# A change to a kernel

A Trainium2 kernel in raw Bass. Each change is traced through the code before it is run; then its result is given, and at the end why.

## The inputs

From the reference program:

~~~python
D_MODEL = 1024
BATCH = 1
SEQ = 1024
DEPTH = 1
DEC_BATCH = 1
DEC_SEQ = 64
PAST_LEN = 2048
CHUNK = 64
D_SSM = 512
SSM_GROUP = 16
N_GROUPS = D_SSM // SSM_GROUP
N_STATE = 64
N_HEADS = 8
N_KV_HEADS = 2
HEAD_DIM = 64
D_ATTN = N_HEADS * HEAD_DIM
KV_GROUP = N_HEADS // N_KV_HEADS
ROPE_DIM = HEAD_DIM // 4
ROPE_THETA = 500000.0
IDX_HEADS = 8
IDX_DIM = 64
TOPK_KEYS = 256
Q_BLOCK = 64
N_EXPERTS = 64
MOE_TOPK = 6
D_EXPERT = 256
D_SHARED = 256
ROUTED_SCALE = 2.5
MOE_BLOCK = 128
LN_EPS = 1e-5
ALPHA = (2 * DEPTH) ** 0.25
BETA = (8 * DEPTH) ** -0.25
IN_WIDTHS = (D_SSM, D_ATTN, N_KV_HEADS * HEAD_DIM, N_KV_HEADS * HEAD_DIM,
             IDX_HEADS * IDX_DIM, IDX_DIM, IDX_HEADS, 2 * D_MODEL)
IN_SPLITS = tuple(int(s) for s in np.cumsum(IN_WIDTHS)[:-1])
D_IN = sum(IN_WIDTHS)
kernel_name = "hybrid_s5_dsa_moe_stream_step"
~~~

The reference program's inputs, by name, type and shape:

~~~text
x_prompt: float32 [1, 1024, 1024]
x_sample: float32 [1, 64, 1024]
cache_k: float32 [1, 1, 2048, 2, 64]
cache_v: float32 [1, 1, 2048, 2, 64]
cache_idx_k: float32 [1, 1, 2048, 64]
state_ssm_re: float32 [1, 1, 32, 64]
state_ssm_im: float32 [1, 1, 32, 64]
w_in: float32 [1, 1024, 3912]
ssm_a_re: float32 [1, 32, 64]
ssm_a_im: float32 [1, 32, 64]
ssm_log_dt: float32 [1, 32]
ssm_b_re: float32 [1, 32, 64, 16]
ssm_b_im: float32 [1, 32, 64, 16]
ssm_c_re: float32 [1, 32, 16, 64]
ssm_c_im: float32 [1, 32, 16, 64]
ssm_d: float32 [1, 512]
w_glu: float32 [1, 512, 2048]
w_attn_proj: float32 [1, 512, 1024]
w_out: float32 [1, 1024, 1024]
ln1_g: float32 [1, 1024]
ln1_b: float32 [1, 1024]
w_router: float32 [1, 1024, 64]
router_bias: float32 [1, 64]
w_exp_gu: float32 [1, 64, 1024, 512]
w_exp_down: float32 [1, 64, 256, 1024]
w_sh_gu: float32 [1, 1024, 512]
w_sh_down: float32 [1, 256, 1024]
ln2_g: float32 [1, 1024]
ln2_b: float32 [1, 1024]
~~~

## The kernel

This version passes the check below. Parts that the changes do not touch are left out, as marked.

~~~python
from contextlib import ExitStack
# ... lines 2 to 8 stand in the diff
SEQ, DEC, PAST = 1024, 64, 2048
T = SEQ + DEC
NT = 9
DK = DM // P
HD, NH, NKV = 64, 8, 2
DS, GC, NG, NS = 512, 16, 32, 64
GP = NG // 2
BL = 8
NJ, NJS = SEQ // BL, DEC // BL
UC = NJ + 1 + NJS
HC = UC + 1
TOPK = 256
NE, MK, DE = 64, 6, 256
EPS = 1e-5
ALPHA = 2.0 ** 0.25
ROUTED_SCALE = 2.5
HID = -1e30
TAKEN = -3e38
KEYS = SEQ + PAST + DEC
NB_MAX = (T * MK) // P + NE
NBP = NB_MAX + 2
ACC = T + P
TWO_PI = 6.283185307179586
ROUND = 12582912.0
def rows(i):
    return P if i < NT - 1 else DEC
def tok(i):
    return slice(i * P, i * P + rows(i))
def keys(i):
    return (0, P * (i + 1)) if i < NT - 1 else (SEQ, PAST + DEC)
def split(n, m):
    return [(a, min(m, n - a)) for a in range(0, n, m)]
MASK_AT = [sum(keys(j)[1] for j in range(i)) for i in range(NT)]
# ... lines 42 to 47 stand in the diff
    def take(self, key, reader, pool, n, value, signals):
        t = (self.turn.get(pool, 0) + n - 1) // n * n % len(pool)
        self.turn[pool] = t + n
        first = pool[t]
        before = [self.reader[b] for b in range(first, first + n)]
        self.at[key] = (first, self.fills[first:first + n])
        if value is None:
            value = self.counts[reader] = self.counts.get(reader, 0) + 1
        for b in range(first, first + n):
            self.reader[b] = (reader, value)
            self.fills[b] += signals
        return first, before
def layer_program(nc, a, out):
    banks = Banks()
    with ExitStack() as ctx:
        def sb(name, shape, dt=F32):
            return ctx.enter_context(nc.sbuf_tensor(name, shape, dt))
        def sem(name):
            return ctx.enter_context(nc.semaphore(name))
        def dram(name, shape, dt=F32):
            return nc.dram_tensor(name, shape, dt, kind="Internal").ap()
        kpad_d = dram("kpad_d", (NG, GC, 15 * GC))
        x1_d = dram("x1_d", (ACC, DM))
        acc_d = dram("acc_d", (ACC, DM))
        blk_d = dram("blk_d", (P, 1), I32)
        psum = ctx.enter_context(nc.psum_tensor("psum", [P, 8, 512], F32))
        arena = sb("arena", [P, 49792])
        def at(off, *shape):
            n = int(np.prod(shape))
            v = arena[:, off:off + n]
            if len(shape) == 1:
                return v
            names = "abcde"[:len(shape)]
            return v.rearrange(f"p ({' '.join(names)}) -> p {' '.join(names)}",
                               **{c: s for c, s in zip(names[1:], shape[1:])})
        xT = at(0, DK, T)
        x1T = xT
        mk = at(8704, MASK_W)
# ... lines 86 to 92 left out
        uT = at(R, NG, UC)
        hp = at(R + 4384, HC, 2, GP)
        u2 = at(32928, NG, BL, GC)
        u2s = at(37024, NG, BL, GC)
        ba = at(41120, 2, GP, BL, GC)
        bopT = at(45216, 2, GP, P)
        xin = [at(32928 + i * DM, DM) for i in range(NT - 1)] + [at(45216, DM)]
        kpad = at(41120, NG, 15, GC)[0:GC]
        cst = at(14848, 2, 2, P)
        u64 = at(32000, DS)
        w_i = at(32928, DK, 584)
        iqT = at(37600, 4, T - 2 * P)
        ikT = at(40928, KEYS)
        zi = at(44064, 2, 640)
        rel = at(45344, 4, 512)
        cikd = at(47392, 16, P)
        rtmp = at(49440, 4, 10, 8)
        y2 = at(32928, BL, DS)
        y2s = at(37024, BL, DS)
        yT = at(41120, 4, T)
        y64 = at(45472, DS)
        wgs = at(R, 2, 16, P)
        sg = at(R + 4096, 4, 384)
        w_q = at(34816, DK, 768)
        qT = at(41088, 4, T)
        zq = at(45440, 2, 768)
        kT = at(R, NKV, KEYS)
        v_tm = at(30400, 25, P)
        kdup = at(33600, 2, 256)
        ckd = at(46976, 4, 256)
# ... lines 123 to 129 stand in the diff
        w_o = at(R, DK, DM)
        xre = at(47104, 2, DM)
        x1 = at(34816, NT, DM)
        ln1 = at(44032, 2, DM)
        w_sg = at(8704, DK, 2 * DE)
        w_sd = at(32320, 2, DM)
        w_r = at(12800, DK, NE)
        hsh = at(13312, 2, DE)
        hst = at(48000, 4, P)
        gcol = sb("gcol", [P, 2])
        sb64 = sb("sb64", [P, NE])
        gsum = sb("gsum", [P, 2])
        hshT = at(13824, 2, DE)
        rk = at(14336, NT, NE)
        cnt = at(14912, 4, NE)
        oh = at(49152, MK, NE)
        oh2 = at(34368, MK, NE)
        ewg = [at(15424, DK, 2 * DE), at(21568, DK, 2 * DE)]
        ewd = [at(15424 + 4096, 2, DM), at(21568 + 4096, 2, DM)]
        xg = [at(0, DM), at(1024, DM)]
        xgT = [at(2048, DK, P), at(3072, DK, P)]
        yb = [at(4096, DM), at(5120, DM)]
        eh = at(6144, 4, DE)
        ehT = [at(7168, 2, P), at(7424, 2, P)]
        onehot = at(27712, 12, P + 2 * NBP)
        empty = at(49152, NBP)
        ln2 = at(10752, 2, DM)
        ident = sb("ident", [P, P])
        tri = sb("tri", [P, P])
        ones = sb("ones", [P, P])
        iota64 = sb("iota64", [P, P])
        rope = sb("rope", [P, NT, 2, 8])
        pst = sb("pst", [P, P])
        ldt = sb("ldt", [P, 2])
        carry = sb("carry", [1, 1])
        par = sb("par", [P, 5, GP])
        sm = sb("sm", [P, 16, GP])
        pw = sb("pw", [P, 2, 9, GP])
        a8 = sb("a8", [P, 2, 2, GP])
        sct = sb("sct", [P, 2, 2, GP])
        dsk = sb("dsk", [GC, NG])
        iws = sb("iws", [P, NT, 8])
        best = sb("best", [P, 8])
# ... lines 173 to 183 left out
        i8 = sb("i8", [P, 8], U32)
# ... lines 185 to 193 left out
        tid = [sb(f"tid{u}", [P, 1], I32) for u in range(2)]
        sid = [sb(f"sid{u}", [P, 1], I32) for u in range(2)]
        dump = sb("dump", [P, 1])
        bexp = sb("bexp", [P, 4])
        bexp_i = sb("bexp_i", [P, 1], I32)
        brow = sb("brow", [1, P], I32)
        npair = sb("npair", [1, 8])
        npair_i = sb("npair_i", [1, 8], I32)
        full = [sem(f"bank_full{b}") for b in range(8)]
        dve_step = sem("dve_step")
        pool_step = sem("pool_step")
        S = {}
        def s(name):
            if name not in S:
                S[name] = sem(name)
            return S[name]
# ... lines 210 to 217 left out
        def take_turned_probs(eng, move, n, q):
            i, _ = ATT[n]
# ... lines 220 to 229 left out
        score_keys = lambda i: [(i, a0, n0) for a0, n0 in split(keys(i)[1], 512)]
        X_PARTS = ((0, 1), (1, 2), (2, 5), (5, NT - 1), (NT - 1, NT))
        x_part = lambda i: next(f"x_loaded{a0}" for a0, a1 in X_PARTS if a0 <= i < a1)
        ATT = [(i, hp_) for i in range(NT) for hp_ in range(NH // 2)]
        key_tiles = lambda i: split(keys(i)[1], P)
        key_groups = lambda i: split(len(key_tiles(i)), 2)
        group_no = {}
        for n, (i, _) in enumerate(ATT):
# ... lines 238 to 242 left out
        step_no = {dc: m for m, dc in enumerate(STEPS)}
# ... lines 244 to 248 left out
        def ahead(n):
            return n - 2 if ATT[n][0] < NT - 1 else n - 1
        def probs_at(n):
            return pr[n % 3] if ATT[n][0] < NT - 1 else pr_s[n % 2]
        score_no = {}
        for i in CHOOSING:
# ... lines 255 to 258 left out
        def _(pe):
# ... lines 260 to 264 left out
            def filled(ins, key, j=0):
                ins.then_inc(full[banks.at[key][0] + j], 1)
# ... lines 267 to 351 left out
            def turn_index(i):
# ... lines 353 to 356 left out
                if i in CHOOSING:
# ... lines 358 to 361 left out
            def scores(i):
# ... lines 363 to 367 left out
                for _, c0, n in score_keys(i):
                    for h in range(NH):
                        b = claim(("s", i, c0, h), "rel_ready")
                        e = h % 2
                        filled(mm(psum[0:r, b, 0:n],
                                  iqT[e * 64:(e + 1) * 64, h // 2, (i - 2) * P:(i - 2) * P + r],
                                  ikT[e * 64:(e + 1) * 64, keys(i)[0] + c0:keys(i)[0] + c0 + n],
                                  start=True, stop=True), ("s", i, c0, h))
            for i in range(NT):
# ... lines 377 to 379 left out
                if i - 2 in CHOOSING:
# ... lines 381 to 411 left out
            b = claim("hst", "states_ready")
            for q in range(4):
                last = tr(psum[0:GP, b, q * P:(q + 1) * P], hp[:, (NJ, HC - 1)[q // 2], q % 2, :], ident[:])
            filled(last, "hst")
# ... lines 416 to 425 left out
            for d in range(DK):
                pe.wait_ge(s(f"wgs_loaded{d % 2}"), 48 * (d // 2 + 1))
                for c, (t0, n) in enumerate(TOK_CHUNKS):
# ... lines 429 to 471 left out
            def logits(n):
                i, hp_ = ATT[n]
# ... lines 474 to 478 left out
                for c0, m in split(keys(i)[1], 512):
                    for e in range(2):
                        b = claim(("l", n, c0, e), "masked", pool=LOGITS)
                        k0 = keys(i)[0] + c0
# ... lines 483 to 485 left out
            def turn_probs(n, q):
                i, _ = ATT[n]
# ... lines 488 to 498 left out
            def values(n, q):
                i, hp_ = ATT[n]
                r, nk = rows(i), keys(i)[1]
# ... lines 502 to 517 left out
            def sums(n):
                r, b = rows(ATT[n][0]), banks.at[("o", n // 2)][0]
                pe.wait_ge(s("rinv_ready"), n + 1)
                for e in range(2):
                    last = mm(psum[e * 64:(e + 1) * 64, b, (2 + n % 2) * P:(2 + n % 2) * P + r],
                              rinv[0:r, n % 4, e:e + 1].broadcast_to([r, HD]), ident[0:r, 0:r],
# ... lines 524 to 526 left out
            def attend(ns):
# ... lines 528 to 531 left out
                for m, (n, q) in enumerate(groups):
# ... lines 533 to 543 left out
            def gate_attention(steps):
                for d, c in steps:
# ... lines 546 to 548 left out
                    for key, w0, src, nk in (("ga", 0, xT, DK), ("ao", 8, aT, 4)):
                        if (key, d, c) in (("ao", *EARLY[0]), ("ao", *LATE[0])):
                            pe.wait_ge(s("aT_ready"), len(ATT if c == 2 else PROMPT) // 2)
# ... lines 552 to 583 left out
            def rank(i):
# ... lines 585 to 587 left out
                if i > 0:
                    pe.wait_ge(s("cum_ready"), i)
                    mm(psum[0:r, b, 0:NE], ones[:, 0:r], cum[:], start=True, stop=False)
# ... lines 591 to 629 left out
            for i in range(NT + 1):
                if 2 <= i < NT:
                    shared_up(i)
                if i == 0:
                    pe.wait_ge(s("cum_ready"), NT)
                    b = claim("cnt", "blocks_planned", 1, pool=SIX)
                    filled(mm(psum[:, b, 0:NE], ones[:], cum[:], start=True, stop=True), "cnt")
# ... lines 637 to 695 left out
        def _(sp):
# ... lines 697 to 710 left out
            for q, name in enumerate(("ssm_a_re", "ssm_a_im")):
                ld(pst[q * GP:(q + 1) * GP, :], flat(a[name][0]), "params_loaded")
            for q, name in enumerate(("state_ssm_re", "state_ssm_im")):
# ... lines 714 to 718 left out
            for q, name in enumerate(("ssm_b_re", "ssm_b_im")):
                ld(braw[:, q, :, :], a[name][0].rearrange("(q e) n c -> (e n) q c", e=2), "b_loaded")
            for q, name in enumerate(("ssm_c_re", "ssm_c_im")):
# ... lines 722 to 738 left out
                   kpad_d.rearrange("g c l -> c g l")[:, :, (7 - t) * GC:(7 - t) * GC + P], "m_loaded")
            for rep in range(2):
                ld(cikd[:, :, rep * HD:(rep + 1) * HD], a["cache_idx_k"][0, 0].rearrange("(j p) d -> p j d", p=P),
                   "cik_loaded")
            for i in range(NT):
                sp.wait_ge(s("zi_roped"), i + 1)
                dst = out["ik_p"][0, 0, tok(i), :] if i < NT - 1 else out["ik_s"][0, 0]
                ld(dst, zi[0:rows(i), i % 2, 512:576], f"ik_stored{i % 2}")
            sp.wait_ge(s("y2s_ready"), 8)
            sp.wait_ge(s("rel_used"), len(score_no))
            for t in range(BL):
                ld(y64[t:DEC:BL, :], y2s[0:NJS, t, :], "y64_ready")
            sp.wait_ge(s("states_ready"), 1)
            for q, key in enumerate(("hre_p", "him_p")):
                ld(out[key][0, 0].rearrange("(q e) n -> q (e n)", e=2), hst[0:16, q, :], "h_stored")
            for q, key in enumerate(("hre_s", "him_s")):
                ld(out[key][0, 0].rearrange("(q e) n -> q (e n)", e=2), hst[0:16, 2 + q, :], "h_stored")
            def load_wgs(d):
                if d >= 2:
                    await_bank(sp, ("val", d - 2, 2))
                u, c = d % 2, slice(d * P, (d + 1) * P)
                ld(wgs[:, u, 0:8, :], by_chunk(w_in[:, 1864 + d * P:1864 + (d + 1) * P]), f"wgs_loaded{u}")
                ld(wgs[:, u, 8:12, :], w_glu[:, c].rearrange("(k p) f -> p k f", p=P), f"wgs_loaded{u}")
                ld(wgs[:, u, 12:16, :], w_glu[:, DM + d * P:DM + (d + 1) * P].rearrange("(k p) f -> p k f", p=P),
                   f"wgs_loaded{u}")
            load_wgs(0)
            load_wgs(1)
            sp.wait_ge(s("yT_ready"), 9)
            ld(w_q, by_chunk(w_in[:, 512:1280]), "w_q_loaded")
            ld(v_tm[:, 8:24, :], a["cache_v"][0, 0].rearrange("(j p) h d -> p j (h d)", p=P), "cv_loaded")
# ... lines 769 to 774 stand in the diff
                for rep in range(2):
                    ld(ckd[:, j % 4, :].rearrange("p (h r d) -> p h r d", h=2, r=2)[:, :, rep, :], ck[j],
                       f"ck_loaded{j % 4}")
            for j in range(4):
                load_cached(j)
            for i in range(NT):
                r = rows(i)
                if 2 <= i < NT - 1:
                    load_cached(2 * i)
                    load_cached(2 * i + 1)
                sp.wait_ge(s("zq_roped"), i + 1)
                kd, vd = (out["k_p"][0, 0, tok(i)], out["v_p"][0, 0, tok(i)]) if i < NT - 1 else \
                    (out["k_s"][0, 0], out["v_s"][0, 0])
                ld(kd.rearrange("t h d -> t (h d)"), zq[0:r, i % 2, 512:640], f"k_stored{i % 2}")
                ld(vd.rearrange("t h d -> t (h d)"), v_tm[0:r, i if i < NT - 1 else 24, :], "v_stored")
            w_ap = a["w_attn_proj"][0]
            def load_wap(w):
                part_, d = WAPS[w]
                if w >= 2:
                    before, d0 = WAPS[w - 2]
                    await_bank(sp, ("ao", d0, 2 if before == "late" else 1))
                ld(wap[:, w % 2, 0:8, :], by_chunk(w_in[:, 2888 + d * P:2888 + (d + 1) * P]), f"wap_loaded{w % 2}")
                ld(wap[:, w % 2, 8:12, :], w_ap[:, d * P:(d + 1) * P].rearrange("(k p) f -> p k f", p=P),
                   f"wap_loaded{w % 2}")
            sp.wait_ge(s("masked"), 2 * sum(len(split(keys(ATT[n][0])[1], 512)) for n in PROMPT))
            for w in range(DK):
                load_wap(w)
            name, value = moved[len(ATT) - 2, len(key_groups(NT - 1)) - 1]
            sp.wait_ge(s(name), value)
            load_wap(DK)
            load_wap(DK + 1)
            sp.wait_ge(s("aT_ready"), len(ATT) // 2)
# ... lines 807 to 819 left out
            for q, name in enumerate(("ln1_g", "ln1_b")):
                ld(ln1[:, q, :], a[name].broadcast_to([P, DM]), "ln1_loaded")
            ld(w_sg, by_chunk(a["w_sh_gu"][0]), "w_s_loaded")
            ld(w_r, by_chunk(a["w_router"][0]), "w_s_loaded")
            ld(rbias[:], a["router_bias"].broadcast_to([P, NE]), "w_s_loaded")
# ... lines 825 to 860 left out
            for q, name in enumerate(("ln2_g", "ln2_b")):
                ld(ln2[:, q, :], a[name].broadcast_to([P, DM]), "ln2_loaded")
# ... lines 863 to 876 left out
            sp.wait_ge(s("h_stored"), 64)
        @block.gpsimd
        def _(pool):
            steps = [0]
            def step(ins):
                steps[0] += 1
                ins.then_inc(pool_step, 1)
                pool.wait_ge(pool_step, steps[0])
# ... lines 885 to 889 left out
            pool.affine_select(out=tri[:], in_=tri[:], compare_op=ALU.is_ge, fill=1.0, base=0,
                               pattern=[[-1, P]], channel_multiplier=1).then_inc(s("constants"), 1)
            pool.memset(ones[:], 1.0).then_inc(s("constants"), 1)
# ... lines 893 to 906 left out
            def scan(n):
                for j in to_scan[:n]:
                    hn = hp[:, j + 1, :, :]
                    step(tt(sct[:], a8[:], hp[:, j, :, :].unsqueeze(1).broadcast_to([P, 2, 2, GP]), ALU.mult))
# ... lines 911 to 915 left out
            def rotate(z, r, i, h0, nh):
                v = z.rearrange("p (h d) -> p h d", d=HD)[:, h0:h0 + nh, :]
                lo, hi = v[:, :, 0:8], v[:, :, 8:16]
                cos = rope[0:r, i, 0, :].unsqueeze(1).broadcast_to([r, nh, 8])
                sin = rope[0:r, i, 1, :].unsqueeze(1).broadcast_to([r, nh, 8])
                tmp = [rtmp[0:r, q, 0:nh, :] for q in range(4)]
                for q, (x, w) in enumerate(((lo, cos), (hi, sin), (lo, sin), (hi, cos))):
                    steps[0] += 1
                    tt(tmp[q], x, w, ALU.mult).then_inc(pool_step, 1)
                pool.wait_ge(pool_step, steps[0])
                steps[0] += 1
                tt(lo, tmp[0], tmp[1], ALU.subtract).then_inc(pool_step, 1)
# ... lines 928 to 937 left out
            for d in range(DK):
                for c, (t0, n) in enumerate(TOK_CHUNKS):
# ... lines 940 to 953 left out
            for m, (d, c) in enumerate(STEPS):
# ... lines 955 to 965 left out
            pool.wait_ge(s("acc_cleared"), 16 * 4)
# ... lines 967 to 973 left out
            for m in range(NT * MK):
# ... lines 975 to 977 left out
                pool.tensor_scalar(onehot[0:rows(i), m % 12, P:P + NBP], iota64[0:rows(i), 0:NBP],
                                   sblk[0:rows(i), i, k:k + 1], tokid[0:rows(i), i:i + 1],
                                   ALU.is_equal, ALU.mult).then_inc(s("token_ready"), 1)
# ... lines 981 to 991 left out
            def carry_wait():
                tt(carry[:], ones[0:1, 0:1], ones[0:1, 0:1], ALU.mult).then_inc(s("carried"), 1)
# ... lines 994 to 1026 left out
        def _(act):
# ... lines 1028 to 1063 left out
            def take_zi(i):
# ... lines 1065 to 1067 left out
                if i >= 2:
                    await_bank(act, ("iqT", i - 2) if i - 2 in CHOOSING else ("ikT", i - 2))
# ... lines 1070 to 1075 left out
            def take_turned(i):
# ... lines 1077 to 1079 left out
                if i in CHOOSING:
# ... lines 1081 to 1090 left out
            for i in range(NT):
# ... lines 1092 to 1094 left out
                if i - 2 in CHOOSING:
# ... lines 1096 to 1102 left out
            for sample in (1, 0):
                r, y = (NJS, y2s) if sample else (NJ, y2)
                for key in [("y", sample, q4, e) for q4 in range(4) for e in range(2)]:
                    take(key, y[0:r].rearrange("p t (q g e c) -> p q e g t c", q=4, g=4, e=2)[:, key[2], key[3]],
                         bank(key)[0:r].rearrange("p (g t c) -> p g t c", g=4, t=BL),
                         "y2s_ready" if sample else "y_ready", ACT.Gelu_apprx_tanh)
            act.wait_ge(s("rel_used"), len(score_no))
            for u in range(2):
                act.wait_ge(s(f"ik_stored{u}"), 16 * (5 - u))
            take("hst", hst[0:16].rearrange("p a n -> p (a n)"), bank("hst")[0:16, :], "states_ready")
            for t in range(BL):
                take(("yt", t), yT[:, :, t:SEQ:BL], quad(("yt", t)), "yT_ready")
            take("yts", yT[:, :, SEQ:T], bank("yts")[:, 0:4 * DEC].rearrange("p (q n) -> p q n", q=4), "yT_ready")
            m = 0
            for d in range(DK):
                for c, (t0, n) in enumerate(TOK_CHUNKS):
                    if m >= 2:
                        act.wait_ge(s("sg_used"), m - 1)
                    for q, key in enumerate(("gs", "glu")):
                        take((key, d, c), sg[:, 2 * (m % 2) + q, 0:n], bank((key, d, c))[:, 0:n], "sg_ready",
                             ACT.Sigmoid)
                    m += 1
                if d == 0:
                    act.wait_ge(s("zeros_ready"), 1)
                    for j in range(2):
                        half = slice(j * 512, j * 512 + 512)
                        act.dma_start(acc_d[T:ACC, half], zeros).then_inc(s("acc_cleared"), 16)
                        act.dma_start(x1_d[T:ACC, half], zeros).then_inc(s("acc_cleared"), 16)
            def take_qkv(i):
                r, z = rows(i), zq[0:rows(i), i % 2, :]
                if i >= 2:
                    await_bank(act, ("qT", i - 2))
                    act.wait_ge(s(f"k_stored{i % 2}"), 16 * (i // 2))
                await_bank(act, ("q", i))
                f(z[:, 0:512], bank(("q", i))[0:r, :])
                await_bank(act, ("kv", i))
                f(z[:, 512:640], bank(("kv", i))[0:r, 0:128])
                f(v_tm[0:r, i if i < NT - 1 else 24, :], bank(("kv", i))[0:r, 128:256]).then_inc(s("zq_ready"), 1)
            def take_qk_turned(i):
                r = rows(i)
                if i == 0:
                    act.wait_ge(s("sg_used"), 3 * DK)
                k0 = i * P if i < NT - 1 else SEQ + PAST
                take(("qT", i), qT[:, :, tok(i)], quad(("qT", i), r), "qT_ready")
                take(("kT", i), kT[:, :, k0:k0 + r], quad(("kT", i), r)[:, 0:2, :], "qT_ready")
            for i in range(NT):
                take_qkv(i)
                if i > 0:
                    take_qk_turned(i - 1)
                    for j in (2 * i - 2, 2 * i - 1):
                        take(("ck", j), kT[:, :, SEQ + j * P:SEQ + (j + 1) * P], quad(("ck", j))[:, 0:2, :],
                             "ckT_ready")
            take_qk_turned(NT - 1)
            def soften(n, e):
                i, _ = ATT[n]
                r, nk = rows(i), keys(i)[1]
                act.wait_ge(s("nbias_ready"), n + 1)
                p = probs_at(n)[0:r, e, 0:nk]
                f(p, p, ACT.Exp, bias=nbias[0:r, n % 2, e:e + 1], scale=HD ** -0.5,
                  accum_out=rsum[0:r, n % 2, e:e + 1]).then_inc(s("probs"), 1)
            def attend(ns):
                for e in range(2):
                    soften(ns[0], e)
                for n, q in group_no:
                    if n in ns:
                        if ns is PROMPT or q < 2:
                            take_turned_probs(act, f, n, q)
                        for e in range(2):
                            if n + 1 in ns and q == (min(e, len(key_groups(ATT[n][0])) - 1) if ns is PROMPT else 1):
                                soften(n + 1, e)
            def gate_attention(steps):
                for d, c in steps:
# ... lines 1175 to 1182 left out
            def norm(i):
# ... lines 1184 to 1194 left out
            for i in range(NT + 2):
# ... lines 1196 to 1199 left out
                if i < NT:
                    norm(i)
# ... lines 1202 to 1261 left out
        def _(dve):
            steps = [0]
            def step(ins):
                steps[0] += 1
                ins.then_inc(dve_step, 1)
                dve.wait_ge(dve_step, steps[0])
            tt, ts, stt = dve.tensor_tensor, dve.tensor_scalar, dve.scalar_tensor_tensor
            dve.wait_ge(s("params_loaded"), 16 * 5)
            dve.tensor_copy(pst[64:80, :].rearrange("q (e n) -> q e n", e=2),
                            ldt[64:80, :].unsqueeze(2).broadcast_to([GP, 2, NS])).then_inc(s("param_rows"), 1)
            dve.wait_ge(s("constants"), 9)
            for u in range(2):
                ts(sid[u][:], dump[:], -1.0, None, ALU.add).then_inc(s("dump_ready"), 1)
# ... lines 1275 to 1279 left out
            step(ts(sm[:, 7, :], sm[:, 6, :], 1.0 / TWO_PI, ROUND, ALU.mult, ALU.add))
            step(ts(sm[:, 7, :], sm[:, 7, :], ROUND, None, ALU.subtract))
            step(stt(sm[:, 8, :], sm[:, 7, :], -6.28125, sm[:, 6, :], ALU.mult, ALU.add))
            step(stt(sm[:, 8, :], sm[:, 7, :], -0.0019350051879882812, sm[:, 8, :], ALU.mult, ALU.add))
            step(stt(sm[:, 8, :], sm[:, 7, :], -(TWO_PI - 6.28125 - 0.0019350051879882812), sm[:, 8, :],
                     ALU.mult, ALU.add))
            ts(sm[:, 2, :], sm[:, 8, :], 3.1415925, -3.1415925, ALU.min, ALU.max).then_inc(s("angle_ready"), 1)
# ... lines 1287 to 1294 left out
            step(ts(sm[:, 11, :], sm[:, 11, :], -2.0, 1.0, ALU.mult, ALU.add))
            tt(pw[:, 0, 1, :], sm[:, 3, :], sm[:, 11, :], ALU.mult)
            step(tt(pw[:, 1, 1, :], sm[:, 3, :], sm[:, 4, :], ALU.mult))
            step(ts(sm[:, 12, :], pw[:, 0, 1, :], -1.0, None, ALU.add))
# ... lines 1299 to 1303 left out
            step(tt(sm[:, 15, :], sm[:, 15, :], sm[:, 6, :], ALU.subtract))
            tt(sm[:, 13, :], sm[:, 13, :], sm[:, 10, :], ALU.mult)
            step(tt(sm[:, 14, :], sm[:, 15, :], sm[:, 10, :], ALU.mult))
            for n in (1, 2, 4):
                xr, xi = pw[:, 0, 1:n + 1, :], pw[:, 1, 1:n + 1, :]
                wr, wi = (pw[:, q, n:n + 1, :].broadcast_to([P, n, GP]) for q in range(2))
# ... lines 1310 to 1315 left out
                tt(pw[:, 0, n + 1:2 * n + 1, :], q[0], q[1], ALU.subtract)
# ... lines 1317 to 1320 left out
            ts(a8[:, 0, 1, :], pw[:, 1, 8, :], -1.0, None, ALU.mult).then_inc(s("s5_operators"), 1)
            dve.wait_ge(s("b_loaded"), 32)
            cr, ci = (sm[:, q, :].unsqueeze(2).broadcast_to([P, GP, GC]) for q in (13, 14))
# ... lines 1324 to 1328 left out
            tt(bbar[:, 0, :, :], q[0], q[1], ALU.subtract)
            step(tt(bbar[:, 1, :, :], q[2], q[3], ALU.add))
            for part_ in range(2):
                for t in range(BL):
                    w = [pw[:, q_, 7 - t, :].unsqueeze(2).broadcast_to([P, GP, GC]) for q_ in range(2)]
# ... lines 1334 to 1338 left out
                step(tt(ba[:, part_, :, :, :], v[0], v[1], ALU.add if part_ else ALU.subtract))
            dve.memset(slot[:], 0.0).then_inc(s("s5_operators"), 1)
            dve.wait_ge(s("c_turned"), 1)
            w = [pw[:, q_, :, :].rearrange("p k g -> p g k").unsqueeze(3).broadcast_to([P, GP, 9, GC])
                 for q_ in range(2)]
            c_ = [craw[:, q_, :, :].unsqueeze(2).broadcast_to([P, GP, 9, GC]) for q_ in range(2)]
# ... lines 1345 to 1347 left out
            step(tt(ca[:, 0, :, :, :], v[0], v[1], ALU.subtract))
            tt(v[0], w[0], c_[1], ALU.mult)
            step(tt(v[1], w[1], c_[0], ALU.mult))
            step(stt(ca[:, 1, :, :, :].rearrange("p g k c -> p (g k c)"), t1, -1.0, t2, ALU.mult, ALU.subtract))
            dve.memset(cum[:], 0.0).then_inc(s("s5_operators"), 1)
            await_bank(dve, ("b", GP - 1))
            dve.memset(kpad[:, :, 0:7, :], 0.0)
            dve.wait_ge(s("d_loaded"), 16)
            dve.wait_ge(s("constants"), 9)
            skip = t1[0:GC, 0:512].rearrange("c (g o) -> c g o", o=GC)
            step(tt(skip, ident[0:GC, 0:GC].unsqueeze(1).broadcast_to([GC, NG, GC]),
                    dsk[:].unsqueeze(2).broadcast_to([GC, NG, GC]), ALU.mult))
            dve.wait_ge(s("k_ready"), 8)
            tt(kpad[:, :, 7, :], kpad[:, :, 7, :], skip, ALU.add).then_inc(s("s5_operators"), 1)
            dve.wait_ge(s("s5_operators"), 4)
            step(dve.memset(mk[:, 0:MASK_AT[2]], 0.0))
            for i in range(2):
                e = MASK_AT[i] + keys(i)[1]
                step(dve.memset(mk[0:64, e - 64:e], HID))
            mask_step = {0: steps[0], 1: steps[0]}
            def add_scores(i):
                r = rows(i)
                for _, c0, n in score_keys(i):
                    o = mk[0:r, MASK_AT[i] + c0:MASK_AT[i] + c0 + n]
                    for h in range(NH):
                        m = score_no[i, c0, h]
                        w, x = iws[0:r, i, h:h + 1], rel[0:r, m % 4, 0:n]
                        dve.wait_ge(s("rel_ready"), m + 1)
                        if h == 0:
                            ins = ts(o, x, w, None, ALU.mult)
                        else:
# ... lines 1379 to 1406 stand in the diff
                    dve.memset(zeros, 0.0).then_inc(s("zeros_ready"), 1)
                add_scores(i)
            choose(CHOOSE_AFTER_SCORES)
            m = 0
            for d in range(DK):
                for c, (t0, n) in enumerate(TOK_CHUNKS):
                    dve.wait_ge(s("sg_ready"), 2 * m + 2)
                    await_bank(dve, ("val", d, c))
                    v_ = sg[:, 2 * (m % 2), 0:n]
# ... lines 1416 to 1422 stand in the diff
                r, p = rows(i), probs_at(n)
                dve.wait_ge(dve_step, mask_step[i])
                chunks = split(keys(i)[1], 512)
                for q, (c0, w) in enumerate(chunks):
                    for e in range(2):
                        key = ("l", n, c0, e)
                        await_bank(dve, key)
                        dve.tensor_tensor_reduce(out=p[0:r, e, c0:c0 + w], in0=bank(key)[0:r, 0:w],
                                                 in1=mk[0:r, MASK_AT[i] + c0:MASK_AT[i] + c0 + w], scale=1.0,
                                                 scalar=TAKEN, op0=ALU.add, op1=ALU.max,
                                                 accum_out=mx[0:r, n % 2, e, q:q + 1]).then_inc(s("masked"), 1)
                        maskings[0] += 1
                dve.wait_ge(s("masked"), maskings[0])
                top = mx[0:r, n % 2, :, 0]
                if len(chunks) > 1:
                    top = mx1[0:r, :]
                    step(dve.reduce_max(top, mx[0:r, n % 2, :, 0:len(chunks)], AX.X))
                ts(nbias[0:r, n % 2, :], top, -HD ** -0.5, None, ALU.mult).then_inc(s("nbias_ready"), 1)
            def take_values(m):
                i, hp_ = ATT[2 * m]
                if m == 0:
                    dve.wait_ge(s("acc_cleared"), 16 * 4)
                    dve.wait_ge(s("h_stored"), 64)
                    dve.wait_ge(s("k_stored0"), 16 * 5)
                    dve.wait_ge(s("k_stored1"), 16 * 4)
                await_bank(dve, ("o", m))
                v, o = quad(("o", m), rows(i)), aT[:, hp_:hp_ + 2, tok(i)]
                step(dve.tensor_copy(o, v[:, 2:4, :]))
                tt(o, v[:, 0:2, :], o, ALU.mult).then_inc(s("aT_ready"), 1)
            def attend(ns):
                mask(ns[0])
                mask(ns[1])
                for n in ns:
                    r = rows(ATT[n][0])
                    dve.wait_ge(s("probs"), 2 * n + 2)
                    dve.reciprocal(rinv[0:r, n % 4, :], rsum[0:r, n % 2, :]).then_inc(s("rinv_ready"), 1)
                    if n % 2 and n - 3 >= ns[0]:
# ... lines 1460 to 1467 stand in the diff
                for n in SAMPLE:
                    r = rows(NT - 1)
                    if n + 1 in SAMPLE:
                        mask(n + 1)
                    dve.wait_ge(s("probs"), 2 * n + 2)
                    dve.reciprocal(rinv[0:r, n % 4, :], rsum[0:r, n % 2, :]).then_inc(s("rinv_ready"), 1)
                    for q in range(2, len(key_groups(NT - 1))):
                        take_turned_probs(dve, dve.tensor_copy, n, q)
                for m in (-2, -1):
                    take_values(len(ATT) // 2 + m)
            def gate_attention(steps):
                for d, c in steps:
                    m, n = step_no[d, c], TOK_CHUNKS[c][1]
                    dve.wait_ge(s("sga_ready"), m + 1)
# ... lines 1482 to 1492 stand in the diff
            def variance(x, r, n):
                if n > 1:
                    dve.wait_ge(s("normed"), n - 1)
                for q_ in range(2):
                    last = dve.bn_stats(stats[0:r, n % 2, q_, :], x[:, q_ * 512:(q_ + 1) * 512])
                step(last)
                step(dve.bn_aggr(mv[0:r, n % 2, :], stats[0:r, n % 2, :, :].rearrange("p a b -> p (a b)")))
                ts(lst[0:r, n % 2, 0:1], mv[0:r, n % 2, 1:2], EPS, None, ALU.add).then_inc(s("var_ready"), 1)
            def scale_shift(r, n):
                dve.wait_ge(s("std_ready"), n + 1)
                step(dve.reciprocal(lst[0:r, n % 2, 2:3], lst[0:r, n % 2, 1:2]))
                stt(lst[0:r, n % 2, 3:4], mv[0:r, n % 2, 0:1], -1.0, lst[0:r, n % 2, 2:3], ALU.mult,
                    ALU.mult).then_inc(s("rstd_ready"), 1)
            def residual(i):
                r = rows(i)
                dve.wait_ge(s(f"xre_loaded{i % 2}"), 16 * (i // 2 + 1))
                f0 = banks.at[("wo", i)][0]
                for j in range(2):
                    await_bank(dve, ("wo", i), j)
                x = xre[0:r, i % 2, :]
                stt(x, x, ALPHA, psum[0:r, f0:f0 + 2, :].rearrange("p b n -> p (b n)"), ALU.mult,
                    ALU.add).then_inc(s("res_ready"), 1)
                dve.wait_ge(s("res_ready"), i + 1)
                variance(x, r, i)
                scale_shift(r, i)
            def expert_match(i):
                r = rows(i)
                step(tt(oh[0:r], iota64[0:r, 0:NE].unsqueeze(1).broadcast_to([r, MK, NE]),
                        idx[0:r, i, 0:MK].unsqueeze(2).broadcast_to([r, MK, NE]), ALU.is_equal))
            def route(i):
                r = rows(i)
                sc = rsc[0:r, i % 2, :]
# ... lines 1525 to 1528 left out
                step(tt(biased, sc, rbias[0:r, :], ALU.add))
# ... lines 1530 to 1533 left out
                step(tt(oh2[0:r], oh[0:r], sc.unsqueeze(1).broadcast_to([r, MK, NE]), ALU.mult))
# ... lines 1535 to 1538 left out
                ts(g, g, gsum[0:r, 1:2], ROUTED_SCALE, ALU.mult, ALU.mult)
# ... lines 1540 to 1547 left out
            def count(i):
                r = rows(i)
                await_bank(dve, ("rk", i))
                dve.tensor_copy(rk[0:r, i, :], bank(("rk", i))[0:r, 0:NE]).then_inc(s("rk_ready"), 1)
                dve.wait_ge(s("sel_ready"), i + 1)
                if i > 0:
                    dve.wait_ge(s("cum_ready"), i)
                tt(cum[0:r, :], cum[0:r, :], sel[0:r, i % 2, :], ALU.add).then_inc(s("cum_ready"), 1)
            def add_shared(i):
# ... lines 1557 to 1561 left out
                stt(x, x, ALPHA, psum[0:r, f0:f0 + 2, :].rearrange("p b n -> p (b n)"), ALU.mult,
                    ALU.add).then_inc(s("base_ready"), 1)
            for i in range(NT + 2):
                if i < NT:
                    residual(i)
                if 0 <= i - 2 < NT:
                    count(i - 2)
                if 0 <= i - 1 < NT:
                    route(i - 1)
            await_bank(dve, "cnt")
            cn, nb_, bend, base_ = (cnt[:, q_, :] for q_ in range(4))
            dve.tensor_copy(cn, bank("cnt")[:, 0:NE]).then_inc(s("blocks_planned"), 1)
            dve.wait_ge(s("blocks_planned"), 1)
            step(ts(nb_, cn, 63.5, 1.0 / P, ALU.add, ALU.mult))
            step(ts(nb_, nb_, ROUND, None, ALU.add))
            step(ts(nb_, nb_, -ROUND, 1.0, ALU.add, ALU.max))
            step(dve.tensor_tensor_scan(bend, ones[:, 0:NE], nb_, 0.0, ALU.mult, ALU.add))
            step(tt(base_, bend, nb_, ALU.subtract))
            step(ts(base_, base_, float(P), None, ALU.mult))
            step(ts(npair[0:1, 0:1], bend[0:1, NE - 1:NE], 0.5, 0.5, ALU.add, ALU.mult))
            step(ts(npair[0:1, 1:2], npair[0:1, 0:1], ROUND, None, ALU.add))
            ts(npair_i[0:1, 0:1], npair[0:1, 1:2], -ROUND, None, ALU.add)
            ts(npair_i[0:1, 1:2], npair[0:1, 1:2], -ROUND, -1.0, ALU.add, ALU.add).then_inc(s("blocks_planned"), 1)
            step(ts(oh[:, 0, :], bend, bexp[:, 0:1], None, ALU.is_le))
            step(dve.reduce_sum(bexp[:, 1:2], oh[:, 0, :], AX.X))
            ts(bexp_i[:], bexp[:, 1:2], float(NE - 1), None, ALU.min).then_inc(s("blocks_planned"), 1)
            def slots(i):
# ... lines 1589 to 1591 left out
                step(tt(oh2[0:r], oh[0:r], rk[0:r, i, :].unsqueeze(1).broadcast_to([r, MK, NE]), ALU.mult))
                step(dve.reduce_sum(slot[0:r, i, 0:MK], oh2[0:r], AX.X))
            def block_and_place():
                step(ts(sblk[:], slot[:], -63.5, 1.0 / P, ALU.add, ALU.mult))
                step(ts(sblk[:], sblk[:], ROUND, None, ALU.add))
                step(ts(sblk[:], sblk[:], -ROUND, None, ALU.add))
                stt(sin_[:], sblk[:], -float(P), slot[:], ALU.mult, ALU.add).then_inc(s("slots_ready"), 1)
                dve.wait_ge(s("slots_ready"), 1)
            def list_rows(u, column):
                ts(tid[u][:], column, 1.0, None, ALU.mult).then_inc(s("tid_ready"), 1)
            dve.wait_ge(s("x1_stored"), 16 * NT)
            for i in range(NT + 1):
                if i < NT:
                    gate_shared(i)
                if i == NT - 1:
# ... lines 1607 to 1610 left out
                    step(ts(empty, tab[:, 0, :], 0.0, dump[:, 0:1], ALU.is_equal, ALU.mult))
                    step(stt(tab[:, 0, :], tab[:, 0, :], -1.0, empty, ALU.add, ALU.add))
# ... lines 1613 to 1621 left out
                for m in planned_in(i):
# ... lines 1623 to 1626 left out
                    ts(o[:, 0:P], iota64[0:r, :], sin_[0:r, m // MK, k:k + 1], None, ALU.is_equal)
                    ts(o[:, P + NBP:], iota64[0:r, 0:NBP], sblk[0:r, m // MK, k:k + 1],
                       gate[0:r, m // MK, k:k + 1], ALU.is_equal, ALU.mult).then_inc(s("onehot_ready"), 1)
# ... lines 1630 to 1638 left out
            def half_y(u, n, blocks, stores):
                dve.wait_ge(s(f"y_stored{u}"), stores)
                ts(sid[u][:], tab[:, 0, bass.ds(n, 1)], 1.0, None, ALU.mult).then_inc(s("sid_ready"), 1)
                ts(gcol[:, u:u + 1], tab[:, 1, bass.ds(n, 1)], 1.0, None, ALU.mult).then_inc(s("gcol_ready"), 1)
                dve.wait_ge(s("gcol_ready"), blocks)
                dve.wait_ge(s("edn_full1"), blocks)
                ts(yb[u][:, 512:1024], psum[:, 5 + 2 * u, :], gcol[:, u:u + 1], None,
# ... lines 1646 to 1686 left out
def rope_table():
    pos = np.zeros(NT * P, np.float32)
    pos[:SEQ] = np.arange(SEQ)
    pos[SEQ:T] = PAST + np.arange(DEC)
    inv = np.float32(500000.0) ** (-np.arange(8, dtype=np.float32) * np.float32(2.0) / np.float32(16.0))
    ang = (pos[:, None] * inv.astype(np.float32)).astype(np.float32)
    return np.stack([np.cos(ang), np.sin(ang)], axis=1).astype(np.float32)
def kernel(**inputs):
    import concourse.bacc as _bacc
    from concourse.bass_utils import run_bass_kernel_spmd as _run
# ... lines 1697 to 1709 left out
~~~

## The check

Each version is built for the chip and then run in the instruction-level simulator with its race detector on. The run must end, and the outputs must be finite and agree with the reference within bounds. A version can fail by a data race, a semaphore race, a deadlock, NaN or inf, wrong values, a read of memory that it has not written, or a refusal by the build. The simulator fills memory that was never written with NaN and refuses most reads of bytes that still belong to an earlier tile.

## Change 1, to the kernel above

~~~diff
--- before.py
+++ after.py
@@ -2,7 +2,7 @@
 import numpy as np
 import concourse.bass as bass
 from concourse import mybir
-F32, I32, U32 = mybir.dt.float32, mybir.dt.int32, mybir.dt.uint32
+F32, F16, I32, U32 = mybir.dt.float32, mybir.dt.float16, mybir.dt.int32, mybir.dt.uint32
 ALU, ACT, AX = mybir.AluOpType, mybir.ActivationFunctionType, mybir.AxisListType
 P = 128
 DM = 1024
@@ -42,6 +42,7 @@
 MASK_W = sum(keys(j)[1] for j in range(NT))
 TOK_CHUNKS = [(0, 384), (384, 384), (768, 320)]
 CHOOSING = list(range(2, NT))
+SELECT = 49064
 class Banks:
     def __init__(self):
         self.fills, self.turn, self.at, self.counts, self.reader = [0] * 8, {}, {}, {}, [None] * 8
@@ -123,7 +124,8 @@
         pr = [at(34816 + 2 * SEQ * j, 2, SEQ) for j in range(3)]
         pr_s = [at(8704, 2, PAST + DEC), at(34816, 2, PAST + DEC)]
         pT = at(33600, 2, 512)
-        zeros = at(48512, 512)
+        zeros = at(47040, 512)
+        flags = arena[:, 48000:48000 + 1056].bitcast(F16)
         aT = at(45440, 4, T)
         wap = at(8704, 2, 12, P)
         sga = at(8704 + 3072, 4, 384)
@@ -769,6 +771,7 @@
             for d in range(2, DK):
                 load_wgs(d)
             ck = a["cache_k"][0, 0].rearrange("(j p) h d -> j p h d", p=P)
+            sp.wait_ge(s("acc_cleared"), 16 * 4)
             def load_cached(j):
                 if j >= 4:
                     await_bank(sp, ("ck", j - 4))
@@ -1379,28 +1382,72 @@
                             dve.wait_ge(s("rel_used"), m)
                             ins = stt(o, x, w, o, ALU.mult, ALU.add)
                         ins.then_inc(s("rel_used"), 1)
-                    if 2 < i < 7:
-                        choose(0.8)
                 dve.wait_ge(s("rel_used"), m + 1)
                 if i < NT - 1:
                     e = MASK_AT[i] + keys(i)[1]
                     step(dve.memset(mk[0:64, e - 64:e], HID))
-            at_round, owed = [0], [0.0]
+            def selection():
+                step(dve.memset(at(SELECT, 9 * 8), 0.0))
+                thr, cnt, sgn, pos, norm, unit, acc, fac, need = (at(SELECT + 8 * q, 8)[:, 0:len(CHOOSING)]
+                                                                 for q in range(9))
+                score = lambda i: mk[0:rows(i), MASK_AT[i]:MASK_AT[i] + keys(i)[1]]
+                def count(op):
+                    for g, i in enumerate(CHOOSING):
+                        r, n = rows(i), keys(i)[1]
+                        last = ts(flags[0:r, 0:n], score(i), thr[0:r, g:g + 1], None, op, ALU.add,
+                                  accum_out=cnt[0:r, g:g + 1])
+                        yield n / 960 + 0.13
+                    step(last)
+                yield from count(ALU.is_ge)
+                step(ts(pos, cnt, TOPK - 0.5, None, ALU.is_ge))
+                step(ts(sgn, pos, 2.0, -1.0, ALU.mult, ALU.add))
+                step(ts(thr, sgn, 2.0 ** -126, None, ALU.mult))
+                yield 0.5
+                yield from count(ALU.is_ge)
+                stt(norm, cnt, TOPK - 0.5, pos, ALU.is_ge, ALU.is_equal)
+                step(tt(thr, sgn, ones[:, 0:len(CHOOSING)], ALU.mult))
+                yield 0.3
+                powers = [126, 64, 32, 16, 8, 4, 2, 1, 0]
+                for w, below in zip(powers, powers[1:]):
+                    yield from count(ALU.is_ge)
+                    step(stt(acc, cnt, TOPK - 0.5, pos, ALU.is_ge, ALU.is_equal))
+                    step(ts(fac, acc, 2.0 ** below, 2.0 ** (below - w), ALU.mult, ALU.max))
+                    step(tt(thr, thr, fac, ALU.mult))
+                    yield 0.5
+                step(tt(unit, thr, sgn, ALU.mult))
+                step(tt(unit, unit, norm, ALU.mult))
+                step(stt(thr, sgn, 1.5, unit, ALU.mult, ALU.mult))
+                yield 0.5
+                for k in range(1, 24):
+                    yield from count(ALU.is_ge)
+                    step(ts(acc, cnt, TOPK - 0.5, 0.5 if k < 23 else 1.0, ALU.is_ge, ALU.subtract))
+                    step(stt(fac, acc, 2.0 ** -k, unit, ALU.mult, ALU.mult))
+                    step(tt(thr, thr, fac, ALU.add))
+                    yield 0.5
+                yield from count(ALU.is_gt)
+                step(ts(need, cnt, -1.0, float(TOPK), ALU.mult, ALU.add))
+                for g, i in enumerate(CHOOSING):
+                    r, n = rows(i), keys(i)[1]
+                    t_, f_ = thr[0:r, g:g + 1], flags[0:r, 0:n]
+                    step(ts(f_, score(i), t_, None, ALU.is_equal))
+                    step(dve.tensor_tensor_scan(f_, ones[0:r, 0:1].broadcast_to([r, n]), f_, 0.0, ALU.mult, ALU.add))
+                    yield 2 * n / 960 + 0.3
+                    step(ts(f_, f_, need[0:r, g:g + 1], None, ALU.is_gt))
+                    step(stt(f_, score(i), t_, f_, ALU.is_equal, ALU.mult))
+                    step(stt(score(i), score(i), t_, f_, ALU.is_lt, ALU.add))
+                    step(ts(score(i), score(i), HID, None, ALU.mult))
+                    mask_step[i] = steps[0]
+                    yield 5 * n / 960 + 0.4
+            pieces, owed = [selection()], [0.0]
             def choose(us):
                 owed[0] += us
-                while owed[0] > 0 and at_round[0] < len(CHOOSING) * TOPK // 8:
-                    i, r_ = CHOOSING[at_round[0] // (TOPK // 8)], at_round[0] % (TOPK // 8)
-                    r, n = rows(i), keys(i)[1]
-                    sc = mk[0:r, MASK_AT[i]:MASK_AT[i] + n]
-                    step(dve.max(best[0:r, :], sc))
-                    step(dve.match_replace(sc, best[0:r, :], sc, TAKEN))
-                    if r_ == TOPK // 8 - 1:
-                        step(ts(sc, sc, TAKEN / 2, HID, ALU.is_gt, ALU.mult))
-                        mask_step[i] = steps[0]
-                    at_round[0] += 1
-                    owed[0] -= 2 * (n / 960 + 0.07)
-            CHOOSE_AFTER_SCORES, CHOOSE_GLU, CHOOSE_QKV, CHOOSE_GATES = 55, 8.6, 84, 7.3
-            CHOOSE_ATTENTION = {5: 1, 6: 2.3, 7: 3.5}
+                while owed[0] > 0 and pieces:
+                    cost = next(pieces[0], None)
+                    if cost is None:
+                        pieces.pop()
+                    else:
+                        owed[0] -= cost
+            CHOOSE_AFTER_SCORES, CHOOSE_GLU = 42, 8.2
             for i in CHOOSING:
                 if i == NT - 1:
                     await_bank(dve, ("cik", 3))
@@ -1416,7 +1463,7 @@
                     tt(v_, bank(("val", d, c))[:, 0:n], v_, ALU.mult).then_inc(s("val_used"), 1)
                     choose(CHOOSE_GLU if m < 3 * DK - 2 else 0)
                     m += 1
-            choose(CHOOSE_QKV)
+            choose(1e9)
             maskings = [0]
             def mask(n):
                 i, _ = ATT[n]
@@ -1460,8 +1507,6 @@
                         take_values((n - 3) // 2)
                     if n + 2 in ns:
                         mask(n + 2)
-                    if CHOOSE_ATTENTION.get(ATT[n][0]):
-                        choose(CHOOSE_ATTENTION[ATT[n][0]])
                 take_values(ns[-1] // 2)
             def attend_sample():
                 mask(SAMPLE[0])
@@ -1482,11 +1527,8 @@
                     await_bank(dve, ("ao", d, c))
                     v_ = sga[:, m % 4, 0:n]
                     tt(v_, bank(("ao", d, c))[:, 0:n], v_, ALU.mult).then_inc(s("ao_used"), 1)
-                    if c < 2:
-                        choose(CHOOSE_GATES)
             attend(PROMPT)
             gate_attention(EARLY)
-            choose(1e9)
             dve.wait_ge(s("mixed_ready"), len(EARLY))
             attend_sample()
             gate_attention(LATE)
~~~

### Trace

1. Hunks in diff order.
 - Import: adds `F16`.
 - `SELECT = 49064`: a column of `arena`.
 - `zeros` moves from column 48512 to 47040, 512 columns. New `flags` covers columns 48000 to 49056, viewed as 2112 fp16 elements.
 - SP: `sp.wait_ge(s("acc_cleared"), 16 * 4)` before the cached-key loads into `ckd`.
 - DVE: the `choose(0.8)` inside `add_scores` goes. The `dve.max`/`match_replace` rounds give way to a generator `selection()` that uses `flags`, nine 8-column vectors at `SELECT`, and `mk`.
 - `choose(CHOOSE_QKV)` becomes `choose(1e9)`. The `choose` calls in `attend`, `gate_attention` and after `gate_attention(EARLY)` go.

2. Extents in fp32 columns of `arena` (49792 wide):
 - `rel = at(45344, 4, 512)`: 45344 to 47392. Slot 3 is 46880 to 47392.
 - `cikd = at(47392, 16, P)`: 47392 to 49440.
 - `ckd = at(46976, 4, 256)`: 46976 to 48000.
 - `hst = at(48000, 4, P)`: 48000 to 48512.
 - `zeros`: 47040 to 47552. `flags`: 48000 to 49056. Selection vectors: 49064 to 49136.
 The new regions stay inside the arena and are disjoint from each other. Since 1056 × 2 = 2112 = PAST + DEC, the widest row of scores fits in `flags`.

3. `zeros` against `ckd`: both hold 47040 to 47552. SP now waits for `acc_cleared` at 64 before `load_cached`. ACT issues four DMAs of 16 at `d == 0` of the GLU loop, which is 64 in all. They wait only for `zeros_ready`, which DVE gives during the scores, while SP's earlier `load_wgs(0)` and `load_wgs(1)` precede the wait. The printed lines show no cycle, and the full count means that all four reads of `zeros` have finished. This overlap closes.

4. `zeros` against `cikd` (47392 to 47552): the memset follows `await_bank(dve, ("cik", 3))`, the last group of turned cached index keys. PE has read `cikd` by then, so this overlap closes.

5. Is `zeros` free of `rel` when it is cleared? The hunk ends at `await_bank(dve, ("cik", 3))`, and the next line is `dve.memset(zeros, 0.0).then_inc(s("zeros_ready"), 1)`. Both stand under `if i == NT - 1`, ahead of `add_scores(i)` for i = 8.
 - Scores before i = 8: the chunks for i = 2..7 are 1, 1, 2, 2, 2, 2 = 10, and times 8 heads that is 80 (m = 0..79, in the order in which DVE consumes them).
 - Tile 8 has 5 chunks × 8 = 40 scores, m = 80..119. Slot 3 takes m = 83, 87 and so on, up to 119.
 - DVE reads `rel[0:r, m % 4, 0:n]`, and for m = 83 n = 512, so the slot fills 46880 to 47392 on partitions 0 to 63. `zeros` covers its columns 160 to 511.
 The old `zeros` lay wholly inside `cikd`. The new one shares 352 columns with a live ring slot.

6. What orders the filling of slot 3 for m = 83 against the memset? ACT's line that fills `rel` is left out. The slot's previous reader is m = 79, whose `ins.then_inc(s("rel_used"), 1)` brings `rel_used` to 80. That is enough for a four-slot ring, and DVE does it before the memset. PE's claim for scores names `rel_ready`, so PE does not follow the memset either. The only signal on the memset is `zeros_ready`, which ACT awaits in the GLU loop, after all scores. With ordinary ring reuse, the fill for m = 83 and the memset are unordered. If the fill lands first, the memset wipes index scores. The exact ACT wait is unseen, so the next step looks for a race that rests on printed lines alone.

7. `flags` against `hst`: 48000 to 48512 is shared. The first `count` executes `ts(flags[0:r, 0:n], score(i), ...)`. For g = 0, i = 2, n = 384, so fp16 elements 0 to 383 cover columns 48000 to 48192. For i = 8 all 1056 columns are written, on partitions 0 to 63. The DVE writes reach partitions 0 to 15, where `hst` lies.
 ACT writes `hst` by `take("hst", hst[0:16]..., "states_ready")`, after `act.wait_ge(s("rel_used"), len(score_no))` and the `ik_stored` waits. SP then awaits `states_ready` and starts four stores from `hst[0:16, q, :]` and `hst[0:16, 2 + q, :]`, which signal `h_stored` (64 in all).

8. Does DVE wait for `h_stored` before writing `flags`? After the last `add_scores(8)`, DVE waits for `rel_used` at m + 1 = 120 and goes straight to `choose(CHOOSE_AFTER_SCORES)`, which is 42. The selection's first step clears the `SELECT` vectors, and then `count` runs with a cost of n / 960 + 0.13 for each tile. The seven tiles sum to (384 + 512 + 640 + 768 + 896 + 1024 + 2112) / 960 + 0.91, about 7.5. So 42 covers several complete counts at once. The only waits within them are on `dve_step`.
 The printed `dve.wait_ge(s("h_stored"), 64)` is in `take_values(0)`, in attention, long after `choose(1e9)` has ended the selection. ACT's `hst` write is released by the same final `rel_used` that releases DVE. Therefore DVE's `flags` writes, ACT's `hst` write and SP's reads are unordered. The overview page of the Trainium skill says that engines run in parallel and meet only through semaphores, and that unsynchronised access to the same memory is a hazard.

9. Could a later DVE wait save it? The GLU loop's `sg_ready` puts later pieces after ACT's `hst` copy, but the pieces bought by 42 run before that loop, so this does not close it. The old selection wrote only `mk` and `best`, so it needed no such wait.

10. Remaining places:
 - The `SELECT` vectors lie above `hst` and above `ckd`, inside the released `cikd`, so they close.
 - `xre` (47104 to 49152) and `aT` (45440 to 49792) come after the selection, which `choose(1e9)` drains before `mask`.
 - `mask_step` for every chosen tile is set before `mask` reads it, because the generator is exhausted.
 - Operands: SBUF on VectorE, with [P, 1] fp32 pointer scalars and an fp32 `accum_out`. The fp16 start is aligned.
 - Scan counts up to 2112 pass fp16's exact integer limit of 2048, but the comparison is with `need`, meant to be at most 256, so rounding above 2048 does not change it.
 - In `count`, successive `flags` writes have no wait between them. VectorE's queue is strict FIFO and nobody reads those flags, so no value depends on it. Whether the detector accepts that pattern the Trainium skill does not say.

11. Weighing: the `zeros`/`rel` overlap is met first in program order and is very likely unordered. The `flags`/`hst` overlap rests on printed lines only: writes by DVE, a write by ACT and DMA reads, with the sole DVE wait on `h_stored` far later. Wrong SSM states or index scores would be the consequence, but the race detector sees the unordered accesses first. The forecast is a data race.

Verdict before the run: it fails with a data race (chance of passing: 3 in 100).

### Result

The version failed with a data race.

~~~text
RaceCondition: Single-core race (core 0)
WRITE(arena) without proper synchronization with prior op WRITE(arena) which is Activation instruction #205, but this WRITE is only synchronized with Activation instructions through #201.
Prior Instruction I-7272 : ACT Activation wait:S[bank_full7]>=24 out=[dt.float32@arena_set+46880:[[49792, 64], [1, 512]]] in=[dt.float32@psum_set+3584:[[4096, 64], [1, 512]], 0, 0.125, 0] func=ActivationFunctionType.Relu  update:S[rel_ready]++1
Current Instruction I-8812 : DVE Memset wait:S[bank_full5]>=19 out=[dt.float32@arena_set+47040:[[49792, 128], [1, 512]]] mode=Const constant=0  update:S[zeros_ready]++1
~~~

## Why change 1 failed

Another version passed the same check. Against the failing version:

~~~diff
--- before.py
+++ after.py
@@ -2,7 +2,7 @@
 import numpy as np
 import concourse.bass as bass
 from concourse import mybir
-F32, F16, I32, U32 = mybir.dt.float32, mybir.dt.float16, mybir.dt.int32, mybir.dt.uint32
+F32, F16, U8, I32, U32 = mybir.dt.float32, mybir.dt.float16, mybir.dt.uint8, mybir.dt.int32, mybir.dt.uint32
 ALU, ACT, AX = mybir.AluOpType, mybir.ActivationFunctionType, mybir.AxisListType
 P = 128
 DM = 1024
@@ -126,6 +126,7 @@
         pT = at(33600, 2, 512)
         zeros = at(47040, 512)
         flags = arena[:, 48000:48000 + 1056].bitcast(F16)
+        hits = [arena[:, 48000 + 528 * u:48000 + 528 * (u + 1)].bitcast(U8) for u in range(2)]
         aT = at(45440, 4, T)
         wap = at(8704, 2, 12, P)
         sga = at(8704 + 3072, 4, 384)
@@ -137,7 +138,7 @@
         w_sd = at(32320, 2, DM)
         w_r = at(12800, DK, NE)
         hsh = at(13312, 2, DE)
-        hst = at(48000, 4, P)
+        hst = at(45984, 4, P)
         gcol = sb("gcol", [P, 2])
         sb64 = sb("sb64", [P, NE])
         gsum = sb("gsum", [P, 2])
@@ -1136,6 +1137,8 @@
                 if i >= 2:
                     await_bank(act, ("qT", i - 2))
                     act.wait_ge(s(f"k_stored{i % 2}"), 16 * (i // 2))
+                if i == 0:
+                    act.wait_ge(s("h_stored"), 64)
                 await_bank(act, ("q", i))
                 f(z[:, 0:512], bank(("q", i))[0:r, :])
                 await_bank(act, ("kv", i))
@@ -1394,10 +1397,12 @@
                 def count(op):
                     for g, i in enumerate(CHOOSING):
                         r, n = rows(i), keys(i)[1]
-                        last = ts(flags[0:r, 0:n], score(i), thr[0:r, g:g + 1], None, op, ALU.add,
-                                  accum_out=cnt[0:r, g:g + 1])
+                        ins = ts(hits[g % 2][0:r, 0:n], score(i), thr[0:r, g:g + 1], None, op, ALU.add,
+                                 accum_out=cnt[0:r, g:g + 1])
+                        steps[0] += 1
+                        ins.then_inc(dve_step, 1)
+                        dve.wait_ge(dve_step, steps[0] - 1 if g < len(CHOOSING) - 1 else steps[0])
                         yield n / 960 + 0.13
-                    step(last)
                 yield from count(ALU.is_ge)
                 step(ts(pos, cnt, TOPK - 0.5, None, ALU.is_ge))
                 step(ts(sgn, pos, 2.0, -1.0, ALU.mult, ALU.add))
@@ -1451,8 +1456,8 @@
             for i in CHOOSING:
                 if i == NT - 1:
                     await_bank(dve, ("cik", 3))
-                    dve.memset(zeros, 0.0).then_inc(s("zeros_ready"), 1)
                 add_scores(i)
+            dve.memset(zeros, 0.0).then_inc(s("zeros_ready"), 1)
             choose(CHOOSE_AFTER_SCORES)
             m = 0
             for d in range(DK):
~~~

The message names `zeros` and slot 3 of the `rel` ring. `zeros = at(47040, 512)` covers columns 47040 to 47552 and `rel = at(45344, 4, 512)` puts slot 3 at 46880 to 47392, so 352 columns are shared.

The memset stands before `add_scores(8)`. Its printed wait `bank_full5>=19` comes from `await_bank(dve, ("cik", 3))`, which says nothing about `rel`. The Relu I-7272 writes 64 partitions at 46880, so it belongs to tile 8, likely m = 83. DVE has consumed scores only up to m = 79. "through #201" against "#205" is a distance of four instructions, the ring depth.

In the passing kernel the memset stood at the same place, but `zeros` at 48512 to 49024 lay wholly inside `cikd`, which that bank wait covers.

The repair moves `dve.memset(zeros, 0.0)` behind the whole `add_scores` loop, where DVE has waited for every `rel_ready` and for `rel_used`. That is a cure.

The rule is in the code and the message; the overview page of the Trainium skill calls unsynchronised concurrent access a real hazard. A chip could be harmed, depending on timing: the memset can erase scores, and likely later fills of slot 3 (up to m = 111 at 512 wide) leave scores in `zeros`, which the DMAs then copy to `acc_d` and `x1_d` (not run).

The trace in hindsight. The forecast was right. Step 5 decided it, with 352 shared columns, and step 6 gave the missing order; the message confirms both. 

Step 6 leaned on ACT's left-out wait, and step 4 on the left-out reads of `cikd`. Step 6 considered only erased scores and overlooked that fills after the memset also spoil `zeros`. The result settles the doubt of step 6.

The second fault, `flags` against `hst` in steps 7 and 8, is not in the message and was not run alone. The passing version does not have it: `hst = at(45984, 4, P)` ends at 46496, below 48000, and `act.wait_ge(s("h_stored"), 64)` guards the new place against `zq`. Step 10's doubt about repeated `flags` writes stays open.

To carry over. When a scratch buffer moves to another address, list every live range at the new columns, and check that the wait before its first write covers those tenants, since the old wait may guard only the old place. Check also that no later fill of a ring there precedes the buffer's last read.
